# A change to a kernel

A Trainium2 kernel in Tile. Each change is traced through the code before it is run; then its result is given, and at the end why.

## The inputs

From the reference program:

~~~python
D_MODEL = 2048
BATCH = 1
SEQ = 512
DEPTH = 1
N_META = 16
SB_HEADS = 8
SB_HEAD_DIM = D_MODEL // 16
SB_WIDTH = SB_HEADS * SB_HEAD_DIM
POOL_WINDOWS = (2, 4, 8, 16)
POOL_GROUPS = len(POOL_WINDOWS)
POOL_WIDTH = D_MODEL // 2
POOL_GROUP_DIM = POOL_WIDTH // POOL_GROUPS
Q_BLOCK = 128
RMS_EPS = 1e-6
IN_SIZES = (SB_WIDTH, SB_WIDTH, SB_WIDTH, SB_WIDTH, POOL_WIDTH, POOL_WIDTH, D_MODEL, D_MODEL)
IN_COLS = sum(IN_SIZES)
DEPTH_2 = 2
MIX_WIDTH = D_MODEL
EPS = 1e-6
BLOCK = 128
NEG = -1e30
SWA_WIDTH = MIX_WIDTH // 2
SWA_HEAD_DIM = 64
SWA_Q_HEADS = SWA_WIDTH // SWA_HEAD_DIM
SWA_KV_HEADS = 2
SWA_GROUP = SWA_Q_HEADS // SWA_KV_HEADS
WINDOW = 128
MLA_WIDTH = MIX_WIDTH - SWA_WIDTH
MLA_V_DIM = 128
MLA_HEADS = MLA_WIDTH // MLA_V_DIM
MLA_NOPE_DIM = 128
MLA_ROPE_DIM = 64
MLA_QK_DIM = MLA_NOPE_DIM + MLA_ROPE_DIM
Q_LORA_RANK = 384
KV_LORA_RANK = 256
ROPE_THETA = 10000.0
A_Q = SWA_Q_HEADS * SWA_HEAD_DIM
A_KV = SWA_KV_HEADS * SWA_HEAD_DIM
A_GATE = SWA_WIDTH
def setup_inputs(seed=0):
    out = dict(first_inputs(seed))
    for name, value in second_inputs(seed + 1).items():
        if name != "x":
            out[name + "_2"] = value
    return out
def setup_inputs(seed=0):
    import zlib
    import numpy as np
    out = dict(_drawn_inputs(seed))
    spreads = {}
    factors = {'meta_tokens': 2.995,
     'norm_gain': 5.166,
     'attn_norm_g_2': 7.321,
     'swa_sinks_2': 29.784,
     'q_a_norm_g_2': 8.0,
     'kv_a_norm_g_2': 8.0,
     'final_norm_g_2': 8.096}
    for name, (base, spread) in spreads.items():
        noise = np.random.default_rng([zlib.crc32(name.encode()), seed]).standard_normal(out[name].shape)
        drawn = base * np.exp(spread * noise) if base else spread * noise
        out[name] = __import__('jax').numpy.asarray(drawn.astype(out[name].dtype))
    for name, factor in factors.items():
        out[name] = (out[name] * factor).astype(out[name].dtype)
    return out
~~~

## The kernel

This version passes the check below. Parts that the changes do not touch are left out, as marked.

~~~python
import numpy as np
import concourse.bass as bass
import concourse.tile as tile
from concourse import mybir
F32 = mybir.dt.float32
F32R = mybir.dt.float32r
AF = mybir.ActivationFunctionType
ALU = mybir.AluOpType
AX = mybir.AxisListType
PSUM = bass.MemoryType.PSUM
DRAM = bass.MemoryType.DRAM
P = 128
D = 2048
KT = D // P
S = 512
META = 16
NT = S + META
EPS = 1e-6
CH = 1024
STAGE_BUFS = 5
H_BUFS = 3
L_BUFS = 3
AHEAD = 2
U_BUFS = 79
HALF = META + S // 2
UW = 2 * HALF
EVEN_ODD = [*range(0, KT, 2), *range(1, KT, 2)]
SIDE_BANKS = 4
STEP = 2500
C_ID, C_MASK, C_TRI, C_END = 0, 128, 256, 384
L_COS, L_SIN, L_D, L_END = 0, 512, 1024, 1536
V_NG, V_FG, V_G0, V_G1, V_FG2, V_PS, V_QA, V_KV, V_SK, V_END = 0, 16, 32, 48, 64, 80, 88, 94, 98, 130
ZC0 = [0, 112, 240, 368, 496]
ZW = [512, 400, 272, 144, 16]
ZN = [128, 128, 128, 128, 16]
def mmcost(n):
    return max(108.0, 216.0 * n / 512)
class Unit:
    def __init__(self, chunks, body):
        self.chunks = chunks
        self.body = body
class Job:
    def __init__(self, load=None, src=None, frees=(), half=False):
        self.load, self.src, self.frees, self.half = load, src or self, frees, half
        self.after = self.later = ()
        self.tile = None
        self.w = load.shape[-1] if load is not None else src.w
class Flush:
    def __init__(self, unit):
        self.unit = unit
class Group:
    def __init__(self, blocks, X, evacs, cols, meta=0):
        self.b, self.X, self.evacs, self.cols, self.meta = blocks, X, evacs, cols, meta
class K:
    def __init__(self, nc, tc, ins, out):
        self.nc, self.tc, self.i, self.out = nc, tc, ins, out
        self.clock = 0.0
        self.gens = []
        self.side_live = 0
        self.hold = None
        self.held = []
    def U(self, name, dt=F32):
        return self.up.tile([P, UW], dt, tag="u", name=name)
    def UR(self, name):
        return self.U(name, F32R)
    def small(self, name):
        return self.smp.tile([P, 4], F32, tag="sm", name=name)
    def bank(self, name):
        return self.pp.tile([P, 512], F32, tag="b", name=name)
    def side_bank(self, name):
        self.side_live += 1
        return self.bank(name)
    def done(self, n=1):
        self.side_live -= n
    def start(self, gen, ready=0.0):
        g = [gen, self.clock + ready, 0, False]
        self.gens.append(g)
        return g
    def advance(self, g):
        try:
            cost, delay, need = next(g[0])
            self.clock += cost
            g[1] = self.clock + delay
            g[2] = need
        except StopIteration:
            g[3] = True
            self.gens.remove(g)
    def poll(self):
        for g in list(self.gens):
            if g[1] <= self.clock and self.side_live + g[2] <= SIDE_BANKS:
                self.advance(g)
        if self.held and self.hold[3]:
            self.release()
    def need(self, *gs):
        for g in gs:
            while not g[3]:
                if self.side_live + g[2] > SIDE_BANKS:
                    others = [x for x in self.gens if x is not g]
                    self.advance(others[0])
                else:
                    self.advance(g)
    def run(self, plan):
        plan = self.expand(plan)
# ... lines 104 to 122 left out
    def fetch(self, n):
        while self.di < min(n, len(self.jobs)):
            j = self.jobs[self.di]
            if j.load is not None:
                if self.raw >= STAGE_BUFS:
                    break
                self.raw += 1
                t = j.tile = self.wp.tile([P, CH], F32, tag="ws", bufs=STAGE_BUFS, name="ws")
                cuts = [0, 256, j.w] if self.di == 0 else [0, j.w]
                for a, b in zip(cuts, cuts[1:]):
                    self.nc.sync.dma_start(t[:, a:b], j.load[:, a:b])
            self.di += 1
    def ahead(self, n):
        n = min(n, len(self.jobs))
        while self.si < n:
# ... lines 138 to 142 left out
            h = self.wp.tile([P, CH], F32R, tag="wh", bufs=H_BUFS, name="wh")
# ... lines 144 to 149 left out
            else:
                l = self.wp.tile([P, CH], F32R, tag="wl", bufs=L_BUFS, name="wl")
# ... lines 152 to 161 left out
            for x, y in late:
                self.nc.gpsimd.dma_start(x.tile[:, :w], y, accum_op=ALU.add)
            self.si += 1
    def chunk(self):
        self.ahead(self.ci + 1 + AHEAD)
        self.fetch(self.si + STAGE_BUFS)
        w = self.split_w.pop(self.ci)
        self.ci += 1
        return w
# ... lines 171 to 199 left out
        q5.after = ((p1, p6),)
# ... lines 201 to 204 left out
            def body():
                wh, wl = self.chunk()
                if first:
                    st[region] = self.bank("g" + region)
                o = st[region][:, c0 - lom:c1 - lom] if c0 < mid else st[region][:, lo - lom:mid - lom]
                mm = nc.tensor.matmul
                nj = len(g.X)
                for part in range(2):
                    for n in range(nj):
                        xh, xl, oh, ol = g.X[n][op]
                        xh, xl = xh[:, oh + c0:oh + c1], xl[:, ol + c0:ol + c1]
                        sl = slice(n * P, n * P + P)
                        if part == 0:
                            mm(o, wh[:, sl], xh, start=first and n == 0, stop=False, skip_group_check=True)
                            mm(o, wh[:, sl], xl, start=False, stop=False, skip_group_check=True)
                        else:
                            mm(o, wl[:, sl], xh, start=False, stop=n == nj - 1, skip_group_check=True)
                        if n % 4 == 3 or part == 0 and n % 2:
                            yield 4 * 118
                after(st[region])
# ... lines 225 to 228 left out
        def after1(a):
            st["y0"], st["y1"] = self.U("y0"), self.U("y1")
            nc.scalar.copy(st["y0"][:, two], a[:, main])
            if g.meta:
                nc.scalar.copy(st["y0"][:, hi:hi + g.meta], a[:, :g.meta])
        def after2(a):
            nc.scalar.copy(st["y0"][:, one], a[:, wide])
        def after5(c):
            nc.vector.tensor_tensor(st["y1"][:, two], c[:, main], st["y0"][:, two], ALU.subtract)
        def after6(b):
            y = st["y1"]
            nc.vector.tensor_tensor(y[:, lo:mid], b[:, main], st["y0"][:, two], ALU.add)
            if g.meta:
                nc.vector.tensor_tensor(y[:, lom:lo], b[:, :g.meta], st["y0"][:, hi:hi + g.meta], ALU.add)
        def after3(c):
            v = st["y1"][:, one]
            nc.vector.tensor_tensor(v, c[:, wide], v, ALU.subtract)
        def after7(b):
            w = st["y1"][:, two]
            nc.vector.tensor_tensor(w, w, b[:, main], ALU.subtract)
            g.evacs[1](st["y1"])
        def after4(b):
            nc.vector.tensor_tensor(st["y0"][:, two], b[:, main], st["y0"][:, two], ALU.add)
            g.evacs[0](st["y0"])
# ... lines 253 to 256 left out
    def mm3(self, out, a, b, start, stop, skip=False):
        (ah, al), (bh, bl) = a, b
        mm = self.nc.tensor.matmul
        mm(out, ah, bh, start=start, stop=False, skip_group_check=skip)
        mm(out, ah, bl, start=False, stop=False, skip_group_check=skip)
        mm(out, al, bh, start=False, stop=stop, skip_group_check=skip)
    def low(self, l, src, h, eng=None):
        (eng or self.nc.vector).tensor_tensor(l, src, h.bitcast(F32), ALU.subtract)
    def split(self, h, l, src, eng=None):
        self.nc.scalar.copy(h, src)
        self.low(l, src, h, eng)
# ... lines 268 to 291 left out
    def evacuate(self, f, b):
        if self.hold is not None and not self.hold[3]:
            self.held.append((f, b))
            if sum(len(x) if isinstance(x, list) else 1 for _, x in self.held) >= 6:
                self.release()
        else:
            f(b)
    def release(self):
        self.need(self.hold)
        self.hold = None
        for f, b in self.held:
            f(b)
        self.held.clear()
# ... lines 305 to 308 left out
        def body():
            if pre:
                pre()
            if ntok <= 512:
                b = self.bank("pm")
                outs = [(b[:, :ntok], lo, lo + ntok)]
            else:
                h = ntok // 2
                b = [self.bank("pm"), self.bank("pm2")]
                outs = [(b[0][:, :h], lo, lo + h), (b[1][:, :h], lo + h, lo + ntok)]
            for c in range(len(chunks)):
                w = self.chunk()
                yield from self.gemm(w, kts[c * 8:c * 8 + 8], rhs, outs, c == 0, c == len(chunks) - 1)
            self.evacuate(evac, b)
        return Unit(chunks, body)
    def pair_unit(self, srcs, rhs, evacs, lo=0, kts=list(range(KT))):
        chunks = [s[:, c * CH:c * CH + CH] for c in range(2) for s in srcs]
        def body():
            bs = [self.bank("pm") for _ in srcs]
            for c in range(2):
                for n, b in enumerate(bs):
                    w = self.chunk()
                    yield from self.gemm(w, kts[c * 8:c * 8 + 8], rhs, [(b[:, :S], lo, lo + S)], c == 0, c == 1)
                    if c == 1:
                        self.evacuate(evacs[n], b)
        return Unit(chunks, body)
    def rsqrt(self, ms, out, n, cost=0):
        nc = self.nc
        y = self.U("rsy")
        t = self.U("rst")
        nc.scalar.activation(y[:, :n], ms[:, :n], AF.Ln)
        nc.scalar.activation(y[:, :n], y[:, :n], AF.Exp, scale=-0.5)
        yield cost, 2500, 0
        nc.vector.tensor_tensor(t[:, :n], y[:, :n], y[:, :n], ALU.mult)
        nc.vector.scalar_tensor_tensor(t[:, :n], t[:, :n], -0.5, ms[:, :n], ALU.mult, ALU.mult)
        nc.vector.scalar_tensor_tensor(out[:, :n], t[:, :n], 1.5, y[:, :n], ALU.add, ALU.mult)
    def colsum(self, accs, n, name, ones=None):
        accs = accs if isinstance(accs, list) else [accs]
        pcs = [(0, n)] if n <= 512 else [(0, n // 2), (n // 2, n)]
        r = []
        for a, b in pcs:
            ps = self.side_bank(name)
            for x, acc in enumerate(accs):
                self.nc.tensor.matmul(ps[:, :b - a], self.ones if ones is None else ones, acc[:, a:b], start=x == 0, stop=x == len(accs) - 1)
            r.append((ps, a, b))
        return r
# ... lines 355 to 367 left out
    def halves(self, acc, n):
        h, l = self.UR("ach"), self.UR("acl")
        self.split(h[:, :n], l[:, :n], acc[:, :n])
        return [h, l]
    def addto(self, acc, src, n, first):
        if first:
            self.nc.gpsimd.tensor_copy(acc[:, :n], src[:, :n])
        else:
            self.nc.gpsimd.tensor_tensor(acc[:, :n], acc[:, :n], src[:, :n], ALU.add)
    def sigmoid_of(self, p, n=S):
        nc = self.nc
        e = self.U("sg")
        nc.vector.tensor_scalar(e[:, :n], p, -80.0, None, ALU.max)
        nc.scalar.activation(e[:, :n], e[:, :n], AF.Exp, scale=-1.0)
        nc.scalar.activation(e[:, :n], e[:, :n], AF.Ln, bias=1.0)
        nc.scalar.activation(e[:, :n], e[:, :n], AF.Exp, scale=-1.0)
        return e
    def build(self):
        nc, tc, i = self.nc, self.tc, self.i
        with tc.tile_pool(name="cst", bufs=1) as cp, tc.tile_pool(name="wp", bufs=1, reuse_waits="tile") as self.wp, \
                tc.tile_pool(name="up", bufs=U_BUFS, reuse_waits="tile") as self.up, \
                tc.tile_pool(name="smp", bufs=16, reuse_waits="tile") as self.smp, \
                tc.tile_pool(name="pp", bufs=8, space=PSUM, reuse_waits="tile") as self.pp, \
                tc.tile_pool(name="dp", bufs=1, space=DRAM) as self.dp, tc.manual_schedule():
            nc.scalar.preload_act_table_set("natural_log_exp_and_others")
            self.vec = cp.tile([P, V_END], F32, name="vec")
            self.cst = cp.tile([P, C_TRI], F32, name="cst")
            self.ident = self.cst[:, C_ID:C_ID + P]
            self.maskneg = self.cst[:, C_MASK:C_MASK + P]
            self.ones = cp.tile([P, P], F32, name="ones")
            nc.vector.memset(self.ones, 1.0)
            self.trir = cp.tile([P, 2 * P], F32R, name="trir")
            self.rsb = cp.tile([P, NT], F32, name="rsb")
            self.v4 = [cp.tile([16, 2, P], F32R, name=f"v4_{n}") for n in range(2)]
            self.xs = [self.dp.tile([KT, P, S], F32, name=f"xs{n}") for n in range(2)]
            self.smd = self.dp.tile([2 * KT, P, S], F32, name="smd")
            self.oad = [self.dp.tile([8, P, S], F32, name=f"oad{n}") for n in range(2)]
            self.opd = [self.dp.tile([8, P, S], F32, name=f"opd{n}") for n in range(2)]
# ... lines 406 to 410 left out
    def vcol(self, base, n):
        return self.vec[:, base + n:base + n + 1]
    def block1(self, plan):
# ... lines 414 to 416 left out
        def load():
            acc = [self.U("acc0"), self.U("acc1")]
            xts = {}
            for n, kt in enumerate(EVEN_ODD):
                if n in (1, 8, 12):
                    self.fetch((1, 8, 12).index(n) + 1)
                xt = xts[kt] = self.U("xt")
                nc.sync.dma_start(xt[:, :NT], i["xT"][kt])
                if n == 0:
                    nc.sync.dma_start(self.vec, i["vec"])
            done = []
            def scale_x():
                kt = EVEN_ODD[len(done)]
                done.append(kt)
                xt = xts[kt]
                h, l = self.UR("xh"), self.UR("xl")
                g = self.vcol(V_NG, kt)
                nc.scalar.activation(h[:, :NT], xt[:, :NT], AF.Copy, scale=g)
                nc.vector.scalar_tensor_tensor(l[:, :NT], xt[:, :NT], g, h[:, :NT].bitcast(F32), ALU.mult, ALU.subtract)
                self.X[kt] = (h, l)
# ... lines 437 to 441 left out
            def sums():
                tri = self.U("tri")
                nc.sync.dma_start(self.cst, i["cst"][:, :C_TRI])
                nc.sync.dma_start(tri[:, :P], i["cst"][:, C_TRI:])
                for kt in range(KT):
                    sq = self.U("sq")
                    nc.scalar.activation(sq[:, :NT], xts[kt][:, :NT], AF.Square)
                    a, e = acc[kt % 2], (nc.gpsimd, nc.vector)[kt % 2]
                    if kt < 2:
                        e.tensor_copy(a[:, :NT], sq[:, :NT])
# ... lines 452 to 460 left out
        def build(xts):
            for j in range(KT // 2):
# ... lines 463 to 467 left out
                nc.vector.tensor_tensor(a[:, HALF:NT], x0[:, HALF:NT], x1[:, HALF:NT], ALU.subtract)
                nc.gpsimd.tensor_tensor(b[:, HALF:NT], x0[:, META:HALF], x0[:, HALF:NT], ALU.subtract)
                nc.vector.tensor_scalar(a[:, :META], x0[:, :META], -1.0, None, ALU.mult)
                nc.vector.tensor_tensor(a[:, META:HALF], a[:, HALF:NT], x0[:, META:HALF], ALU.subtract)
                nc.vector.tensor_tensor(b[:, :HALF], x1[:, :HALF], a[:, :HALF], ALU.add)
                yield 0, 900, 0
                h, l = self.UR("sh"), self.UR("sl")
                self.split(h[:, :NT], l[:, :NT], a[:, :NT])
                s4 = self.UR("s4")
                self.split(s4[:, :HALF], s4[:, HALF:], b[:, :HALF])
                b3.append(b)
                X0, X1 = self.X[2 * j], self.X[2 * j + 1]
# ... lines 480 to 483 left out
        def build3():
            self.need(st["build"])
            for j, b in enumerate(b3):
                h, l = self.X[2 * j]
                c = slice(HALF, NT)
                self.split(h[:, c], l[:, c], b[:, c])
            self.X.clear()
        X = self.X
        XS = self.XS = []
        b3 = []
        hd = [dict() for _ in range(8)]
        self.oa, self.op = [None] * 8, [None] * 8
        def wt(n):
            return i["w_in"][n]
        def rs_mult(y, c=1.0, lo=META):
            nc.vector.scalar_tensor_tensor(y[:, lo:NT], y[:, lo:NT], c, self.rsb[:, lo:NT], ALU.mult, ALU.mult)
        def gate_gen(y, done):
            yield 0, 0, 0
            e, p = self.U("sg"), y[:, META:NT]
            nc.vector.tensor_scalar(e[:, :S], p, -80.0, None, ALU.max)
            yield 0, 1500, 0
# ... lines 505 to 507 left out
            yield 0, 500, 0
            nc.scalar.activation(e[:, :S], e[:, :S], AF.Exp, scale=-1.0)
            yield 0, 1500, 0
            nc.gpsimd.tensor_tensor(e[:, :S], p, e[:, :S], ALU.mult)
            done(e)
        def ev_gate(d, key):
            def f(y):
                rs_mult(y)
                d["g", key] = self.start(gate_gen(y, lambda e: d.__setitem__(key, e)), 1500)
            return f
        def split_gen(y, lo, done, eng=None):
            yield 0, 0, 0
            h, l = self.UR("eh"), self.UR("el")
            nc.scalar.copy(h[:, :NT - lo], y[:, lo:NT])
            yield 0, 1000, 0
            self.low(l[:, :NT - lo], y[:, lo:NT], h[:, :NT - lo], eng)
            done((h, l))
        def ev_q(d):
            def f(y):
                rs_mult(y, P ** -0.5)
                d["gq"] = self.start(split_gen(y, META, lambda r: d.__setitem__("q", r)), 1500)
            return f
        def ev_k(d):
            def f(y):
                rs_mult(y, 1.0, 0)
                def done(r):
                    d["k"] = r
                    self.need(d["gq"])
                    d["gen"] = self.start(self.stick(d))
                self.start(split_gen(y, 0, done, nc.gpsimd), 1500)
            return f
        def ev_v(d):
            def f(y):
                rs_mult(y, 1.0, 0)
                d["v"] = y
            return f
        def group(n0, n1, evacs, meta=0):
            blocks = [i["w_in"][n][:, c:c + CH] for n in (n0, n1) for c in (0, CH)]
            return Group(blocks, XS, evacs, (META, HALF, NT), meta)
        def sig(n, p):
            self.start(sig_gen(n, p), 1500)
        def sig_gen(n, p):
            yield 0, 0, 0
            e = self.U("sg")
            nc.vector.tensor_scalar(e[:, :S], p, -80.0, None, ALU.max)
            yield 0, 1500, 0
            nc.scalar.activation(e[:, :S], e[:, :S], AF.Exp, scale=-1.0)
            yield 0, 500, 0
            nc.scalar.activation(e[:, :S], e[:, :S], AF.Ln, bias=1.0)
            yield 0, 500, 0
            nc.scalar.activation(e[:, :S], e[:, :S], AF.Exp, scale=-1.0)
            nc.sync.dma_start(self.smd[n], e[:, :S])
        def ev_m(n):
            def f(b):
                p = self.U("p")
                nc.vector.tensor_tensor(p[:, :S], b, self.rsb[:, META:NT], ALU.mult)
                sig(n, p[:, :S])
            return f
        def sv_m(n):
            def f(y):
                rs_mult(y)
                sig(n, y[:, META:NT])
            return f
        us, gps, ug = {}, {}, {}
        def ev_u(t):
            def f(u):
                rs_mult(u, 1.0, 0)
                ug[t] = self.start(pool_gen(t, u), 1500)
            return f
        def pool_gen(t, u):
            yield 0, 0, 0
            g = t // 2
            w = 2 << g
            cur, k = u, 1
            while k < w:
                nx = self.U("win")
                lo = META - w + 2 * k
                nc.gpsimd.tensor_tensor(nx[:, lo:NT], cur[:, lo:NT], cur[:, lo - k:NT - k], ALU.add)
                cur, k = nx, 2 * k
                yield 0, 1400, 0
            pl = self.U("pl")
            nc.vector.scalar_tensor_tensor(pl[:, :S], cur[:, META:NT], 1.0 / w, u[:, META:NT], ALU.mult, ALU.subtract)
            yield 0, 1000, 0
            h, l = self.UR("plh"), self.UR("pll")
            nc.scalar.copy(h[:, :S], pl[:, :S])
            yield 0, 1000, 0
            self.low(l[:, :S], pl[:, :S], h[:, :S])
            us[t] = (h, l)
        def spill_gen(t, src, dst):
            yield 0, 0, 0
            h, l = self.UR("sph"), self.UR("spl")
            nc.scalar.copy(h[:, :S], src[:, :S])
            nc.sync.dma_start(dst[0][t], h[:, :S].bitcast(F32))
            yield 0, 1000, 0
            self.low(l[:, :S], src[:, :S], h[:, :S])
            nc.sync.dma_start(dst[1][t], l[:, :S].bitcast(F32))
        def mix(g):
            chunks = [i["w_pl"][g]]
            def body():
                w = self.chunk()
                self.need(ug.pop(2 * g), ug.pop(2 * g + 1), gps["g", 2 * g], gps["g", 2 * g + 1])
                rhs = [us.pop(2 * g), us.pop(2 * g + 1)]
                for e in range(2):
                    b = self.bank("pm")
                    yield from self.gemm(w, [0, 1], rhs, [(b, 0, S)], True, True, off=e * P, stride=2 * P)
                    t = 2 * g + e
                    o = self.U("opf")
                    nc.vector.scalar_tensor_tensor(o[:, :S], b, self.vcol(V_PS, t), gps.pop(t)[:, :S], ALU.mult, ALU.mult)
                    self.start(spill_gen(t, o, self.opd), 1500)
            return Unit(chunks, body)
        def reload(dst, src, ts):
            def f():
                for t in ts:
                    h, l = dst[t] = self.UR("rh"), self.UR("rl")
                    nc.sync.dma_start(h[:, :S].bitcast(F32), src[0][t])
                    nc.sync.dma_start(l[:, :S].bitcast(F32), src[1][t])
            return f
        self.spill_gen = spill_gen
        NP = 8
        plan.append(load)
        plan.append(self.pair_unit([wt(48), wt(49)], X, [ev_m(0), ev_m(1)], lo=META, kts=EVEN_ODD))
        for n in range(2, NP):
            plan.append(self.unit(wt(48 + n), X, ev_m(n), lo=META, kts=EVEN_ODD))
        plan.append(build3)
        def gate_group(n):
            return [group(48 + n, 49 + n, (sv_m(n), sv_m(n + 1)))]
        ms_ = iter(range(NP, 2 * KT, 2))
        rest = []
        for g in range(4):
            a, b = 2 * g, 2 * g + 1
            rest.append([group(32 + a, 33 + a, (ev_u(a), ev_u(b)), META)])
            rest.append(gate_group(next(ms_)))
            rest.append([group(40 + a, 41 + a, (ev_gate(gps, a), ev_gate(gps, b)))])
            rest.append(gate_group(next(ms_)))
            rest.append(gate_group(next(ms_)) + ([mix(g)] if g < 3 else []))
        for h in range(8):
            d = hd[h]
            d["n"] = h
            plan.append(group(h, 24 + h, (ev_q(d), ev_gate(d, "gs"))))
            plan.append(group(8 + h, 16 + h, (ev_k(d), ev_v(d)), META))
            for x in rest[h * 5 // 2:(h + 1) * 5 // 2]:
                plan += x
        def attention_done():
            self.need(*list(self.gens))
            reload(self.oa, self.oad, range(8))()
        plan.append(Flush(mix(3)))
        plan.append(XS.clear)
        plan.append(attention_done)
        merged = [None] * KT
        sm = {}
        def pre_s(base, n):
            def f():
                for j in ([0, 1] if n == 0 else [n + 1] if n + 1 < KT else []):
                    sm[base + j] = self.U("sm")
                    nc.sync.dma_start(sm[base + j][:, :S], self.smd[base + j])
            return f
        def ev_ya(n):
            def f(b):
                merged[n] = self.U("mg")
                nc.vector.tensor_tensor(merged[n][:, :S], b, sm.pop(n)[:, :S], ALU.mult)
            return f
        for n in range(KT):
            plan.append(self.unit(i["w_au"][n], self.oa, ev_ya(n), pre=pre_s(0, n)))
            if n in (3, 7):
                plan.append(reload(self.op, self.opd, range(n - 3, n + 1)))
        ms = []
        def ev_yp(n):
            def f(b):
                if n == 0:
                    self.oa.clear()
                t, mg = self.U("yp"), merged[n]
                nc.vector.tensor_tensor(t[:, :S], b, sm.pop(KT + n)[:, :S], ALU.mult)
                nc.vector.tensor_tensor(t[:, :S], t[:, :S], mg[:, :S], ALU.add)
                h, l = self.UR("mh"), self.UR("ml")
                self.split(h[:, :S], l[:, :S], t[:, :S])
                ms.append((h, l))
                merged[n] = None
            return f
        for n in range(KT):
            plan.append(self.unit(i["w_pu"][n], self.op, ev_yp(n), pre=pre_s(KT, n)))
        acc = {}
        def ev_out(n):
            def f(b):
                if n == 0:
                    self.op.clear()
                    acc[0], acc[1] = self.U("acc1"), self.U("acc2")
                xr, hs, fg = xres.pop(n), self.U("hs"), self.U("fgx")
                nc.vector.tensor_tensor(hs[:, :S], b, xr[:, :S], ALU.add)
                nc.scalar.activation(fg[:, :S], hs[:, :S], AF.Copy, scale=self.vcol(V_FG, n))
                nc.sync.dma_start(self.xs[0][n], fg[:, :S])
                h, l = self.UR("xh"), self.UR("xl")
                g = self.vcol(V_G0, n)
                nc.scalar.activation(h[:, :S], fg[:, :S], AF.Copy, scale=g)
                nc.vector.scalar_tensor_tensor(l[:, :S], fg[:, :S], g, h[:, :S].bitcast(F32), ALU.mult, ALU.subtract)
                for a, t in ((0, hs), (1, fg)):
                    sq = self.U("sq")
                    nc.scalar.activation(sq[:, :S], t[:, :S], AF.Square)
                    self.addto(acc[a], sq, S, n == 0)
                self.X.append((h, l))
            return f
        xres = {}
        def pre_x(n):
            def f():
                xres[n] = self.U("xr")
                nc.sync.dma_start(xres[n][:, :S], i["xT"][n][:, META:])
            return f
        for n in range(KT):
            plan.append(self.unit(i["w_out"][n], ms, ev_out(n), pre=pre_x(n)))
        def rms2():
            ms.clear()
            self.norm = self.hold = self.start(self.rms_both(acc))
# ... lines 719 to 739 left out
        acc.clear()
    def stick(self, d):
        nc = self.nc
        mm = nc.tensor.matmul
        q, k, v = d.pop("q"), d.pop("k"), d.pop("v")
        yield 0, 3000, 2
        self.need(d["g", "gs"])
        ps, p4 = self.side_bank("pv"), self.side_bank("pv4")
        for b in range(4):
            nc.tensor.transpose(ps[:, b * P:b * P + P], v[:, b * P:b * P + P], self.ident)
        nc.tensor.transpose(p4[:16, :P], v[:, 4 * P:NT], self.ident)
        vh, vl = self.UR("vh"), self.UR("vl")
        nc.scalar.copy(vh[:, :S], ps)
        self.low(vl[:, :S], ps, vh[:, :S])
        v4 = self.v4[d["n"] % 2]
        nc.scalar.copy(v4[:, 0], p4[:16, :P])
        self.low(v4[:, 1], p4[:16, :P], v4[:, 0])
        del v
        self.done(2)
        yield 5 * 109, 3000, 1
        z, sp, am, cum, spf, spa, af = {}, {}, {}, {}, {}, {}, {}
        rest = [self.UR("sph"), self.UR("spl")], [self.UR("ah"), self.UR("al")], [self.UR("ch"), self.UR("cl")]
        off = {2: 0, 3: 272, 4: 416}
        def place(which, b):
            if b >= 2:
                return [t[:ZN[b], off[b]:off[b] + ZW[b]] for t in rest[which]]
            return [t[:, :ZW[b]] for t in (self.UR("sh"), self.UR("sl"))]
        def mask(t, b):
            dw = min(112 if b == 0 else P, ZW[b])
            base = META if b == 0 else 0
            nc.gpsimd.affine_select(t[:ZN[b], :dw], t[:ZN[b], :dw], [[1, dw]], ALU.is_gt, 0.0, base=base, channel_multiplier=-1)
        def scores(b):
            nb, w, c0 = ZN[b], ZW[b], ZC0[b]
            z[b] = self.side_bank("z")
            o = z[b][:nb, :w]
            ks, qs = slice(b * P, b * P + nb), slice(c0, S)
            self.mm3(o, (k[0][:, ks], k[1][:, ks]), (q[0][:, qs], q[1][:, qs]), True, True, True)
            a = spa[b] = self.U("spa")[:nb, :w]
            nc.scalar.activation(a, o, AF.Abs)
            nc.scalar.activation(a, a, AF.Exp, scale=-1.0)
            nc.scalar.activation(a, a, AF.Ln, bias=1.0)
            return 3 * mmcost(w)
        def soft(b):
            nb, w = ZN[b], ZW[b]
            s = spf[b] = spa.pop(b)
            nc.vector.scalar_tensor_tensor(s, z[b][:nb, :w], 0.0, s, ALU.max, ALU.add)
            mask(s, b)
            return 0
        def halves(b):
            s = spf[b]
            sp[b] = place(0, b)
            self.split(sp[b][0], sp[b][1], s, nc.gpsimd if b < 2 else None)
            if b == 4:
                cum[4] = sp[4]
            elif b:
                n2 = ZN[b + 1]
                nc.gpsimd.tensor_tensor(s[:n2, P:], s[:n2, P:], spf.pop(b + 1), ALU.add)
            return 0
        def later(b):
            cum[b] = place(2, b)
            self.split(cum[b][0], cum[b][1], spf[b])
            return 0
        def weights(b):
            nb, w = ZN[b], ZW[b]
            o = z.pop(b)
            c = 0
            parts = [(sp.pop(b), b, self.trir[:nb, :nb])]
            if b < 4:
                parts.insert(0, (cum.pop(b + 1), b + 1, self.trir[:ZN[b + 1], P:P + nb]))
            for t, b2, lhs in parts:
                lo = ZC0[b2] - ZC0[b]
                for x in range(2):
                    mm(o[:nb, lo:lo + ZW[b2]], lhs, t[x], start=False, stop=b2 == b and x == 1, skip_group_check=True)
                    c += mmcost(ZW[b2])
            a = af[b] = self.U("af")[:nb, :w]
            dg = o[:nb, :min(112 if b == 0 else P, w)]
            nc.vector.tensor_scalar(dg, dg, 0.0, None, ALU.min)
            nc.scalar.activation(a, o[:nb, :w], AF.Exp)
            self.done()
            mask(a, b)
            return c
        def probs(b):
            am[b] = place(1, b)
            self.split(am[b][0], am[b][1], af.pop(b))
            return 0
        W, Z = weights, scores
        for ops, need in (
            (((Z, 4), (Z, 3)), 1),
            (((soft, 4), (soft, 3), (Z, 2)), 1),
            (((halves, 4), (halves, 3), (soft, 2), (Z, 1)), 0),
            (((later, 3), (halves, 2), (soft, 1)), 0),
            (((later, 2), (halves, 1), (W, 4), (W, 3)), 1),
            (((later, 1), (Z, 0), (probs, 4), (probs, 3)), 0),
            (((W, 2), (soft, 0)), 0),
            (((W, 1), (halves, 0), (probs, 2)), 0),
            (((probs, 1),), 0),
            (((W, 0),), 0),
            (((probs, 0),), 1),
        ):
            c = 0
            for f, b in ops:
                c += f(b)
            yield c, STEP, need
        k = q = None
        yield 0, 1500, 1
        spf.clear()
        rest[0].clear()
        rest[2].clear()
        o = self.side_bank("o")
        c = 0
# ... lines 850 to 857 left out
        yield c, 1500, 0
        yield from self.spill_gen(d["n"], t, self.oad)
    def layer(self, plan, l):
        nc, i = self.nc, self.i
        X = self.X
        w2 = i["w_in_2"][l]
        st = {}
        def rs_ready():
            if self.norm is not None:
                self.need(self.norm)
                self.norm = None
        def scaled(b, name, c=1.0):
            rs_ready()
            t = self.U(name)
            nc.vector.scalar_tensor_tensor(t[:, :S], b, c, self.rsb[:, :S], ALU.mult, ALU.mult)
            return t
        def ev_ka(b):
            t = scaled(b, "kf")
            st["K"] = []
            for kv in range(2):
                hh, ll = self.UR("khh"), self.UR("kll")
                src = t[64 * kv:64 * kv + 64, :S]
                own, oth = slice(64 * kv, 64 * kv + 64), slice(64 - 64 * kv, 128 - 64 * kv)
                nc.scalar.copy(hh[own, :S], src)
                nc.scalar.copy(hh[oth, :S], src)
                self.low(ll[own, :S], src, hh[own, :S])
                self.low(ll[oth, :S], src, hh[own, :S])
                st["K"].append((hh, ll))
        def ev_va(b):
            st["gv"] = self.start(va_gen(scaled(b, "vf")))
# ... lines 888 to 903 left out
        def stack(t):
            sa, sb = self.UR("sa"), self.UR("sb")
            nc.scalar.copy(sa[:64, :S], t[:64, :S])
            nc.scalar.copy(sb[64:, :S], t[64:, :S])
            self.low(sa[64:, :S], t[:64, :S], sa[:64, :S])
            self.low(sb[:64, :S], t[64:, :S], sb[64:, :S])
            return sa, sb
        qs = {}
        self.ya = ya = []
        def ev_qa(n):
            def f(b):
                qs[n] = stack(scaled(b, "qf", 64 ** -0.5))
            return f
        def gate(b):
            p, gs = scaled(b, "p"), self.U("gs")
            e = self.sigmoid_of(p[:, :S])
            nc.gpsimd.tensor_tensor(gs[:, :S], p[:, :S], e[:, :S], ALU.mult)
            return gs
        def ev_ga(n):
            def f(b):
                self.need(st["gv"])
                self.swa_last = self.start(self.swa(l, n, qs.pop(n), gate(b), st["K"][n // 4], st["V"][n // 4], ya), 3000)
            return f
        def constants(**which):
            def f():
                for name, c in which.items():
                    t = self.U("lc")
                    nc.sync.dma_start(t[:, :S], i["lay"][:, c:c + S])
                    setattr(self, name, t)
            return f
        plan.append(self.pair_unit([w2[8], w2[9]], X, [ev_ka, ev_va]))
        plan.append(constants(dist=L_D))
# ... lines 936 to 941 left out
        def ev_c(key, n, last):
            def f(b):
                t = scaled(b, "cf")
                if n == 0:
                    accs[key] = self.U("cacc")
                sq = self.U("sq")
                nc.scalar.activation(sq[:, :S], t[:, :S], AF.Square)
                self.addto(accs[key], sq, S, n == 0)
                cf[key].append(t)
                if last:
                    st["g" + key] = self.start(norm_c(key))
            return f
        def norm_c(key):
# ... lines 955 to 960 left out
            for n in range(nf):
                t = cf[key][n]
                h, lo = self.UR("cnh"), self.UR("cnl")
                nc.vector.scalar_tensor_tensor(t[:, :S], t[:, :S], self.vcol(base, n), rc[:, :S], ALU.mult, ALU.mult)
                self.split(h[:, :S], lo[:, :S], t[:, :S])
                cn[key].append((h, lo))
            cf[key].clear()
            yield 0, 0, 0
        def rope(x, n, use):
            t1, t2 = self.U("rp1"), self.U("rp2")
            yield 0, 800, 0
            nc.gpsimd.tensor_tensor(t1[:n, :S], x[:n, :S], self.cos[:n, :S], ALU.mult)
            for a in range(0, n, 32):
                o = a + 32 if a % 64 == 0 else a - 32
                nc.vector.tensor_tensor(t2[o:o + 32, :S], x[a:a + 32, :S], self.sin[a:a + 32, :S], ALU.mult)
            yield 0, 2500, 0
            nc.gpsimd.tensor_tensor(t1[:n, :S], t1[:n, :S], t2[:n, :S], ALU.add)
            yield 0, 1500, 0
            use(t1)
# ... lines 980 to 982 left out
            def body():
                b = self.bank("pm")
                for c in range(2):
                    w = self.chunk()[0]
                    for n in range(8):
                        for p in range(2):
                            mm = nc.tensor.matmul
                            mm(b, w[:, n * P:n * P + P], X[8 * c + n][p][:, :S], start=c + n + p == 0, stop=c + n + p == 9)
                        yield 2 * mmcost(S)
                rs_ready()
                x, t = self.U("krf"), self.U("krt")
                nc.scalar.copy(t[:64, :S], b[64:])
                nc.vector.tensor_tensor(x[:64, :S], b[:64], t[:64, :S], ALU.add)
                nc.vector.tensor_tensor(x[:64, :S], x[:64, :S], self.rsb[:64, :S], ALU.mult)
                def use(r):
                    h, lo = self.UR("krh"), self.UR("krl")
                    nc.scalar.copy(h[:64, :S], r[:64, :S])
                    nc.scalar.copy(h[64:, :S], r[:64, :S])
                    self.low(lo[:64, :S], r[:64, :S], h[:64, :S])
                    self.low(lo[64:, :S], r[:64, :S], h[:64, :S])
                    st["KR"] = (h, lo)
                st["gr"] = self.start(rope(x, 64, use))
            return Unit(chunks, body)
        plan.append(constants(cos=L_COS, sin=L_SIN))
# ... lines 1007 to 1012 left out
        def ev_gb(n):
            def f(b):
                gb[n] = gate(b)
            return f
# ... lines 1017 to 1020 left out
        def head(h):
            hh, ll = self.UR("mh"), self.UR("ml")
            def f(b):
                nc.scalar.copy(hh[:, :S], b)
                self.low(ll[:, :S], b, hh[:, :S])
            return (hh, ll), f
# ... lines 1027 to 1029 left out
            def body():
                if n == 0:
                    self.need(st["gq"], st["gk"], st["gr"])
                cq, ck = cn["q"], cn["k"]
                d = {}
                pr[n] = d
                c = self.chunk()
                b = self.bank("pm")
                yield from self.gemm(c, [0, 1, 2], cq, [(b, 0, S)], True, True)
                x = self.U("qrf")
                nc.scalar.copy(x[:, :S], b)
                def use(r):
                    d["qr"] = stack(r)
                d["gr"] = self.start(rope(x, P, use))
                b = self.bank("pm")
                d["qn0"], f = head(0)
                yield from self.gemm(c, [0, 1, 2], cq, [(b, 0, S)], True, True, off=384)
                f(b)
                c = self.chunk()
                b = self.bank("pm")
                d["kn0"], f = head(0)
                yield from self.gemm(c, [0, 1], ck, [(b, 0, S)], True, True, off=512)
                f(b)
                vs = []
                for half in range(2):
                    b = self.bank("pm")
                    for t in range(2):
                        ts = slice((2 * half + t) * P, (2 * half + t) * P + P)
                        for kt in range(2):
                            ws = slice(kt * 256, kt * 256 + 256)
                            self.mm3(b[:, t * 256:t * 256 + 256], (ck[kt][0][:, ts], ck[kt][1][:, ts]),
                                     (c[0][:, ws], c[1][:, ws]), kt == 0, kt == 1)
                        yield 6 * 109
                    pv, f = head(0)
                    f(b)
                    vs.append(pv)
                d["v"] = vs
                self.start(self.mla(l, 2 * n, d, st["KR"], gb.pop(2 * n), yb), 8000)
                c = self.chunk()
                b = self.bank("pm")
                d["qn1"], f = head(1)
                yield from self.gemm(c, [0, 1, 2], cq, [(b, 0, S)], True, True)
                f(b)
                b = self.bank("pm")
                d["kn1"], f = head(1)
                yield from self.gemm(c, [0, 1], ck, [(b, 0, S)], True, True, off=384)
                f(b)
                self.start(self.mla(l, 2 * n + 1, d, st["KR"], gb.pop(2 * n + 1), yb), 8000)
                if n == 3:
                    cn["q"].clear()
                    cn["k"].clear()
            return Unit(chunks, body)
        part = {}
        def ev_wa(n):
            def f(b):
                xr = xres.pop(n)
                part[n] = self.U("part")
                nc.vector.tensor_tensor(part[n][:, :S], b, xr[:, :S], ALU.add)
            return f
        xres = {}
        def pre_x(n):
            def f():
                for j in ([0, 1] if n == 0 else [n + 1] if n + 1 < KT else []):
                    xr = xres[j] = self.U("xr")
                    nc.sync.dma_start(xr[:, :S], self.xs[l][j])
                    if l == 0:
                        nc.gpsimd.tensor_tensor(xr[:, :S], xr[:, :S], self.rs1, ALU.mult)
            return f
        def clear_x():
            self.need(self.swa_last)
            X.clear()
            st.pop("K")
            st.pop("V")
        plan.append(clear_x)
        wo = i["w_out_2"][l]
        at = {0: [0], 3: [1], 7: [2], 10: [3]}
# ... lines 1106 to 1110 left out
        def drain():
            ya.clear()
            self.need(*list(self.gens))
            ybl.extend(yb[n] for n in range(8))
            yb.clear()
        plan.append(drain)
        acc = {}
        def ev_wb(n):
            def f(b):
                if n == 0:
                    acc[0] = self.U("xacc")
                x = self.U("x1")
                nc.vector.tensor_tensor(x[:, :S], b, part.pop(n)[:, :S], ALU.add)
                sq = self.U("sq")
                nc.scalar.activation(sq[:, :S], x[:, :S], AF.Square)
                self.addto(acc[0], sq, S, n == 0)
                nc.sync.dma_start(self.xs[1][n], x[:, :S])
                h, lo = self.UR("xh"), self.UR("xl")
                g = self.vcol(V_G1, n)
                nc.scalar.activation(h[:, :S], x[:, :S], AF.Copy, scale=g)
                nc.vector.scalar_tensor_tensor(lo[:, :S], x[:, :S], g, h[:, :S].bitcast(F32), ALU.mult, ALU.subtract)
                X.append((h, lo))
# ... lines 1133 to 1136 left out
            def end():
                ybl.clear()
                self.norm = self.hold = self.start(self.rms_gen(acc.pop(0), S, D, self.rsb))
            plan.append(end)
            return
        H = S // 2
        NL = H_BUFS
        xg, kept, rests = {}, {}, []
        def ev_last(n, lo, hi):
            def f(b):
                if n == 0:
                    acc[0] = self.U("xacc")
                w = hi - lo
                x, sq = self.U("x2"), self.U("sq")
                nc.vector.tensor_tensor(x[:, :w], b[:, :w], part[n][:, lo:hi], ALU.add)
                def rest():
                    yield 0, 1200, 0
                    nc.scalar.activation(sq[:, :w], x[:, :w], AF.Square)
                    if n == 0:
                        nc.gpsimd.tensor_copy(acc[0][:, lo:hi], sq[:, :w])
                    elif n < KT - 1:
                        nc.gpsimd.tensor_tensor(acc[0][:, lo:hi], acc[0][:, lo:hi], sq[:, :w], ALU.add)
                    for t in range(lo // H, hi // H):
                        key = n // 2, t
                        if key not in xg:
                            xg[key] = self.U("xg")
                        c = t * H - lo
                        nc.scalar.activation(xg[key][:, n % 2 * H:n % 2 * H + H], x[:, c:c + H], AF.Copy, scale=self.vcol(V_FG2, n))
                rests.append(self.start(rest()))
                if n == KT - 1:
                    self.need(*rests)
                    g = self.start(finish(lo // H, [acc[0][:, lo:hi], sq]))
                    if hi == S:
                        self.need(g)
            return f
        def store(t, n, x):
            dst = self.out[2 * n:2 * n + 2].rearrange("a p c -> p a c")[:, :, t * H:t * H + H]
            (nc.sync, nc.scalar)[n % 2].dma_start(dst, x[:, :S].rearrange("p (a c) -> p a c", a=2))
        def finish(t, accs):
            rs = self.U("rsl")
            late = []
            yield from self.rms_gen(accs, H, D, rs, 0 if t else 500, True)
            for n in range(KT // 2):
                x = xg.pop((n, t))
                x3 = x[:, :S].rearrange("p (a c) -> p a c", a=2)
                eng = nc.gpsimd if n in ((1, 4, 6) if t else (0, 3)) else nc.vector
                eng.tensor_tensor(x3, x3, rs[:, :H].unsqueeze(1).to_broadcast([P, 2, H]), ALU.mult)
                late.append((n, x))
# ... lines 1185 to 1190 left out
        def half(n, t):
            def body():
                if not t:
                    kept[n] = self.chunk()
                b = self.bank("pm")
                yield from self.gemm(kept[n], range(8), ybl, [(b[:, :H], t * H, t * H + H)], True, True)
                ev_last(n, t * H, t * H + H)(b)
            return Unit([] if t else [wo[n][:, CH:]], body)
# ... lines 1199 to 1203 left out
    def swa(self, l, n, S2, gs, kk, vv, ya):
# ... lines 1205 to 1210 left out
        for a in range(2):
# ... lines 1212 to 1237 left out
            for qb in range(4):
                t = pb[qb // 2][:, (qb % 2) * 256:(qb % 2) * 256 + 256]
                nc.gpsimd.tensor_scalar(t, t, sm[:, qb:qb + 1], 1.0, ALU.mult, ALU.mult)
            pr[a] = pb
        S2 = None
# ... lines 1243 to 1247 left out
            def tr(kb, qb):
                half = 0 if qb == kb + 1 or kb == 0 and qb == 0 else 1
                c = (kb % 2) * 256 + (qb - kb) * P
                s = (qb % 2) * 256 + half * P
                nc.tensor.transpose(t[kb // 2][:, c:c + P], pb[qb // 2][:, s:s + P], self.ident)
# ... lines 1253 to 1268 left out
        for a in range(2):
# ... lines 1270 to 1277 left out
            nc.vector.tensor_tensor(y[r, :S], o[r], t[r, :S], ALU.add)
        nc.gpsimd.tensor_tensor(y[:, :S], y[:, :S], gs[:, :S], ALU.mult)
        self.done(2)
        yield 16 * 109, 4000, 0
        self.split(h[:, :S], lo[:, :S], y[:, :S], nc.gpsimd)
        ya.append((h, lo))
    def mla(self, l, hd, d, kr, gs, yb):
# ... lines 1285 to 1325 left out
        for qb in (3, 2, 0, 1):
            bk, c0 = place[qb]
            t = pb[bk][:, c0:c0 + (qb + 1) * P]
            nc.gpsimd.tensor_scalar(t, t, sm[:, qb:qb + 1], 1.0, ALU.mult, ALU.mult)
        yield 0, 5000, 3
        where = {0: (0, 0), 1: (1, 0), 3: (1, 384), 2: (2, 0)}
# ... lines 1332 to 1362 left out
        yield c, 1500, 0
        self.split(h[:, :S], lo[:, :S], y[:, :S], nc.gpsimd)
        yb[hd] = (h, lo)
def layouts(v):
    c = np.ascontiguousarray
    f = np.float32
    def coltiles(w, n):
        k = w.shape[0] // P
        return c(w[:, :n * P].reshape(k, P, n, P).transpose(2, 1, 0, 3).reshape(n, P, k * P))
    def cols(g):
        return g.reshape(-1, P).T
# ... lines 1374 to 1419 left out
    lay[:, L_COS:L_COS + S] = np.tile(cs, (4, 1))
# ... lines 1421 to 1423 left out
def kernel(**inputs):
    import concourse.bacc as bacc
    from concourse.bass_utils import run_bass_kernel_spmd
    arrays = layouts({n: np.asarray(t) for n, t in inputs.items()})
    nc = bacc.Bacc("TRN2", target_bir_lowering=False, num_devices=1, dynamic_dma_scratch_size=4096)
    ins = {n: nc.dram_tensor(n, t.shape, mybir.dt.from_np(t.dtype), kind="ExternalInput").ap() for n, t in arrays.items()}
    out = nc.dram_tensor("out", (KT, P, S), F32, kind="ExternalOutput").ap()
    with tile.TileContext(nc) as tc:
        K(nc, tc, ins, out).build()
    res = run_bass_kernel_spmd(nc, [arrays], core_ids=[0])
    o = res.results[0]["out"].reshape(D, S)
    return np.ascontiguousarray(o.T).reshape(1, S, D)
~~~

## The check

Each version is built for the chip and then run in the instruction-level simulator with its race detector on. The run must end, and the outputs must be finite and agree with the reference within bounds. A version can fail by a data race, a semaphore race, a deadlock, NaN or inf, wrong values, a read of memory that it has not written, or a refusal by the build. The simulator fills memory that was never written with NaN and refuses most reads of bytes that still belong to an earlier tile. Tile gives a tile its slot at its first write; tiles of one tag take their slots in the order in which the code first writes them, while other ready work may be reordered; a deadlock over slots is found when the kernel is built.

## Change 1, to the kernel above

~~~diff
--- before.py
+++ after.py
@@ -17,16 +17,16 @@
 NT = S + META
 EPS = 1e-6
 CH = 1024
-STAGE_BUFS = 5
+STAGE_BUFS = 4
 H_BUFS = 3
 L_BUFS = 3
 AHEAD = 2
-U_BUFS = 79
+U_BUFS = 81
 HALF = META + S // 2
 UW = 2 * HALF
 EVEN_ODD = [*range(0, KT, 2), *range(1, KT, 2)]
 SIDE_BANKS = 4
-STEP = 2500
+STEP = 4000
 C_ID, C_MASK, C_TRI, C_END = 0, 128, 256, 384
 L_COS, L_SIN, L_D, L_END = 0, 512, 1024, 1536
 V_NG, V_FG, V_G0, V_G1, V_FG2, V_PS, V_QA, V_KV, V_SK, V_END = 0, 16, 32, 48, 64, 80, 88, 94, 98, 130
@@ -556,7 +556,7 @@
             nc.scalar.activation(e[:, :S], e[:, :S], AF.Ln, bias=1.0)
             yield 0, 500, 0
             nc.scalar.activation(e[:, :S], e[:, :S], AF.Exp, scale=-1.0)
-            nc.sync.dma_start(self.smd[n], e[:, :S])
+            nc.scalar.dma_start(self.smd[n], e[:, :S])
         def ev_m(n):
             def f(b):
                 p = self.U("p")
@@ -597,10 +597,11 @@
             yield 0, 0, 0
             h, l = self.UR("sph"), self.UR("spl")
             nc.scalar.copy(h[:, :S], src[:, :S])
-            nc.sync.dma_start(dst[0][t], h[:, :S].bitcast(F32))
+            nc.scalar.dma_start(dst[0][t], h[:, :S].bitcast(F32))
             yield 0, 1000, 0
             self.low(l[:, :S], src[:, :S], h[:, :S])
-            nc.sync.dma_start(dst[1][t], l[:, :S].bitcast(F32))
+            yield 0, 1500, 0
+            nc.scalar.dma_start(dst[1][t], l[:, :S].bitcast(F32))
         def mix(g):
             chunks = [i["w_pl"][g]]
             def body():
@@ -635,21 +636,21 @@
         rest = []
         for g in range(4):
             a, b = 2 * g, 2 * g + 1
-            rest.append([group(32 + a, 33 + a, (ev_u(a), ev_u(b)), META)])
-            rest.append(gate_group(next(ms_)))
-            rest.append([group(40 + a, 41 + a, (ev_gate(gps, a), ev_gate(gps, b)))])
-            rest.append(gate_group(next(ms_)))
-            rest.append(gate_group(next(ms_)) + ([mix(g)] if g < 3 else []))
+            rest.append(gate_group(next(ms_)) + gate_group(next(ms_)))
+            rest.append([group(32 + a, 33 + a, (ev_u(a), ev_u(b)), META),
+                         group(40 + a, 41 + a, (ev_gate(gps, a), ev_gate(gps, b)))])
+            if g == 3:
+                rest[-1].append(reload(self.oa, self.oad, range(4)))
+            rest[-1] += gate_group(next(ms_)) + ([mix(g)] if g < 3 else [])
         for h in range(8):
             d = hd[h]
             d["n"] = h
             plan.append(group(h, 24 + h, (ev_q(d), ev_gate(d, "gs"))))
             plan.append(group(8 + h, 16 + h, (ev_k(d), ev_v(d)), META))
-            for x in rest[h * 5 // 2:(h + 1) * 5 // 2]:
-                plan += x
+            plan += rest[h]
         def attention_done():
             self.need(*list(self.gens))
-            reload(self.oa, self.oad, range(8))()
+            reload(self.oa, self.oad, range(4, 8))()
         plan.append(Flush(mix(3)))
         plan.append(XS.clear)
         plan.append(attention_done)
@@ -788,7 +789,7 @@
         def halves(b):
             s = spf[b]
             sp[b] = place(0, b)
-            self.split(sp[b][0], sp[b][1], s, nc.gpsimd if b < 2 else None)
+            self.split(sp[b][0], sp[b][1], s)
             if b == 4:
                 cum[4] = sp[4]
             elif b:
~~~

### Trace

1. The diff, hunk by hunk.
- Constants: `STAGE_BUFS` 5→4 (tag "ws", `[P, CH]` fp32, the gate in `fetch`); `U_BUFS` 79→81 (tag "u"); `STEP` 2500→4000 (delay between the steps of `stick`).
- `sig_gen`: the store to `self.smd[n]` moves from the sync queue to the scalar queue.
- `spill_gen`: both stores to `dst` (`oad`, `opd`) move to the scalar queue; one more `yield` stands before the low store.
- `rest`: 20 entries become 8, one per head; `reload(self.oa, self.oad, range(4))` enters `rest[7]`.
- `attention_done`: reloads `range(4, 8)` only.
- `halves` in `stick`: the low part for b = 0, 1 moves from GpSimd to VectorE.

2. SBUF space. A "ws" slot is 1024·4 = 4096 B per partition; one fewer frees 4096 B. A "u" slot is `UW` = 2·(16+256) = 544 fp32 = 2176 B; two more add 4352 B. Net growth is 256 B. In bytes:
- u: 81·2176 = 176256.
- ws, wh, wl: (4+3+3)·4096 = 40960.
- cst pool: vec 520, cst 1024, ones 512, trir 1024, rsb 2112, two v4 2048 = 7240.
- smp: 16 slots of 16 B = 256, or 512 at 32 B each.
- Sum about 224700 to 225000, plus 4096 of DMA scratch (`dynamic_dma_scratch_size=4096`) = about 228800 to 229100.
The Trainium skill, "SBUF — State Buffer", gives 224 KiB active per partition, 229376 B, so about 300 to 570 B remain. Does it fit? On the printed tiles, yes. Lines 406 to 410 are left out, and any further reserve is not printed, so the margin is thin.

3. Staging with four slots. `fetch` stops at `if self.raw >= STAGE_BUFS: break`, and the tag is allocated with `bufs=STAGE_BUFS`, so gate and slot count shrink together. `load` calls `fetch(1)`, `fetch(2)`, `fetch(3)`, at most three tiles, below four. The decrement of `raw` and the effect of `q5.after` on how long a staged tile is kept lie in `ahead` and `products`, which are left out. The accumulating DMA into `x.tile[:, :w]` shows that some tiles are held as sources for later jobs; how many at once cannot be counted from the printed lines. This remains an open deadlock or build risk.

4. The new plan. `ms_` = range(8, 32, 2) has 12 values. Each g calls `next(ms_)` three times, 12 in all, so every `smd[8..31]` is written. `rest` holds two entries per g, indices 0 to 7, matching `rest[h]`.
- h=0: gates 8, 10.
- h=1: u0/u1, gp0/gp1, gate 12, `mix(0)`.
- h=3: u2/u3, gp2/gp3, gate 18, `mix(1)`.
- h=7: u6/u7, gp6/gp7, the reload, gate 30; then `Flush(mix(3))`.
Are `ug[2g]` and `gps["g", 2g]` set when `mix(g)` reads them? The u group now stands two groups ahead of `mix(g)` and the gp group one group ahead, with a gate group between. The need for `Flush` on `mix(3)` shows that units can be interleaved by `expand`, which is left out. A gate group still separates producers from `mix`, and `self.need(...)` finishes the generators before `us.pop`.

5. The early reload: are `oad[0][0..3]` and `oad[1][0..3]` written in trace order before it? The writer is `yield from self.spill_gen(d["n"], t, self.oad)` at the end of `stick`. No `need` guards the new reload, so the clock decides.
- `stick(3)` starts at the evacuation of the k/v group of h=3.
- Its delays: 3000 + 3000 + 11·4000 + 1500 + 1500 + 1000 + 1500 ≈ 55500, plus matmul costs near 7300.
- A group has seven products, each with 16 yields·... counted by the body: for nj = 8, part 0 yields at n = 1, 3, 5, 7 and part 1 at n = 3, 7, six yields of 472, so 2832 a product and about 19800 a group.
- Groups between `stick(3)` and the reload: 3 in `rest[3]`, 4 for h=4 (2+2), 5 for h=5, 4 for h=6, 4 for h=7 ahead of the reload. That is 20 groups, about 396000 clock units.
Against about 63000 needed, head 3 has been spilled long before, unless the bank gate stalls it.

6. Side banks with the longer `STEP`. `poll` advances a generator only if `side_live + g[2] <= SIDE_BANKS`. Two `stick` starts are 4 or 5 groups apart, 79000 to 99000 units, more than the about 63000 one head lasts. So two heads do not compete for the four side banks. Within one head the order of Z and W steps is unchanged, and so is the peak of live "z" banks. The bank gate therefore does not stall head 3, which closes step 5.

7. DRAM ordering of spill and reload. The store now issues on the scalar queue and the load on the sync queue. Queue order never ordered them; the Trainium skill, "DMA: Bandwidth & Descriptors", states that a DMA reading what another wrote needs the first one's completion wait. `oad`, `opd` and `smd` are pool tiles, `self.dp.tile(...)`, so Tile tracks the write and the read and places that wait. Heads 4 to 7 store into other slices of the same tiles, some after the early reload; the slices are disjoint. Heads 4 to 7 are loaded after `self.need(*list(self.gens))`, which also runs the added yield to its end.

8. Legality and neighbours on the scalar queue. The stores are fp32 to fp32 through `.bitcast(F32)`, SBUF to DRAM, with no cast, which an HWDGE queue such as ACT's accepts. The high store follows `nc.scalar.copy(h...)` and depends on it. The low store waits for VectorE's `self.low`, whose input `h` was copied earlier on ScalarE, so the wait points backwards in program order and forms no cycle. The `smd` store follows the last Exp into `e`.

9. `halves`. `self.low` falls back to `nc.vector` and reads `s` and `h`, both SBUF tiles from partition 0. For b = 1 the later `nc.gpsimd.tensor_tensor(s[:n2, P:], ...)` overwrites `s` after a VectorE read; Tile records this write-after-read on the tile. The subtraction is the same fp32 operation.

10. "u" slots. The early reload holds 8 more tiles while `XS` is still live and `stick(7)` runs. The pool gains only 2. At that point `us`/`gps` tiles for one pool group are live, and they now live for a shorter span than before, since u, gp and `mix` fall within one head. The number of tiles held by `XS` and by `product` is in lines left out, so the peak cannot be totalled; a shortage would show as a slot deadlock at build.

11. Weighing. No printed line shows a certain fault. Possible ones, in the order met: an SBUF refusal (step 2, a few hundred bytes of margin), a slot deadlock on "u" or "ws" (steps 3 and 10), then an unwritten read of `oad`. The riskiest new access is `reload(self.oa, self.oad, range(4))`; it is closed by `yield from self.spill_gen(d["n"], t, self.oad)` being traced some 17 groups earlier on a tracked DRAM tile. The forecast is a pass, with deadlock at build as the main alternative.

Verdict before the run: it passes the check (chance of passing: 62 in 100).

### Result

The version deadlocked.

~~~text
DeadlockException: Deadlock detected!
Tile rl_10404 (needed by I-10406, InstDMACopy from kernel.py::624) is waiting for a slot of tag 'u' of pool 'up' (bufs=81); all of that tag's slots are held by eh_10081, eh_9851, el_10082, el_9852, plh_10368, pll_10369, rh_10391, rh_10395, rh_10399, rh_10403, rl_10392, rl_10396, rl_10400, s4_476, s4_534, s4_582, s4_641, s4_687, s4_732, s4_780, s4_823, sg_9728, sh_472, sh_530, sh_578, sh_637, sh_683, sh_728, sh_776, sh_819, sl_473, sl_531, sl_579, sl_638, sl_684, sl_729, sl_777, sl_820, spa_10212, spa_10276, spa_10340, sph_10194, spl_10195, vh_10154, vl_10155, win_10384, xh_136, xh_142, xh_146, [cut]
If the tiles on a line above must be live at the same time, raise bufs= for their tag or give some of them another tag.
  line 1432, in kernel: with tile.TileContext(nc) as tc:
~~~

## Trying a fix

Step 10 names this fault: the early reload's eight tiles against a pool gain of two. `rl_10404` is the eighth; with `bufs=81`, seven reload tiles hold slots beside the `s4`, `sh`, `sl`, `xh` tiles of `XS` and stick tiles such as `vh_10154`. The holder list is cut.

~~~diff
--- before.py
+++ after.py
@@ -640,6 +640,4 @@
             rest.append([group(32 + a, 33 + a, (ev_u(a), ev_u(b)), META),
                          group(40 + a, 41 + a, (ev_gate(gps, a), ev_gate(gps, b)))])
-            if g == 3:
-                rest[-1].append(reload(self.oa, self.oad, range(4)))
             rest[-1] += gate_group(next(ms_)) + ([mix(g)] if g < 3 else [])
         for h in range(8):
@@ -654,4 +652,5 @@
         plan.append(Flush(mix(3)))
         plan.append(XS.clear)
+        plan.append(reload(self.oa, self.oad, range(4)))
         plan.append(attention_done)
         merged = [None] * KT
~~~

After `XS.clear` the many operand tiles can be released, so eight reload tiles fit, still ahead of the generator drain in `attention_done`. Heads 0 to 3 are stored long before. Without the reload, head 7 carries much the same load as heads 1, 3 and 5, which the message does not name. Left are the new `STEP` near the final flush and the four staging slots later in the plan; these could hide a second fault. Chance of passing: 80 in 100.

The patched version passed the check.

The run confirms that the slots suffice once the early reload stands behind `XS.clear`; the patched version was not run on a chip. The patch cures the fault. Heads 0 to 3 still load ahead of the drain in `attention_done`, but no longer beside head 7's last gate group, so that overlap is given up. That `XS` holds the named tiles rests on left-out lines. The other hunks were tested only together.

## Why change 1 failed

The rule comes from the message: tiles of one tag that must be live together have to fit its `bufs`. Before change 1, `attention_done` traced all 16 reload tiles after `plan.append(XS.clear)`, when the operand tiles were finished.

The wait likely never clears because the load stands on `nc.sync` ahead of later `fetch` loads, on which the holders' remaining readers depend. The message does not print that cycle.

No program is produced.

On a chip. The build stops while the instructions are being ordered, so no program exists and nothing reaches a chip.

The trace in hindsight. Step 10 reached the place and then stopped: "the peak cannot be totalled". It named a slot deadlock as possible, but step 11 forecast a pass without an estimate.

The printed code supports one. `build` makes `sh`, `sl`, `s4` for 8 values of j, 24 tiles. It also reads `X0, X1`, and `build3` rewrites `X[2 * j]`, which points to 32 `xh`/`xl` likely kept until `XS.clear`, though the lines that fill `XS` are left out. On that reading they make 56 and leave 25 for `stick(7)`, `y0`/`y1`, the pool and gate tiles and 8 reload tiles.

"Shorter span" missed that the u6/u7 group moved from h=6 to h=7, on top of `stick(7)`.

Step 11 named the right line but closed only its data order. The SBUF sizes and the four "ws" slots are unchanged in the patched version, so neither was a fault for the check.

To carry over. When a change moves tile-allocating loads ahead of the point where a large set of same-tag tiles is finished, count the tiles of that tag live at the new position against `bufs`, even as a lower bound. Showing that the source data is already written does not show that a slot is free.
